# A change to a kernel

A Trainium2 kernel in raw Bass. Each change is traced through the code before it is run; then its result is given, and at the end why.

## The inputs

From the reference program:

~~~python
D_MODEL = 1024
BATCH = 1
SEQ = 256
DEPTH = 2
HEAD_DIM = 64
SWA_Q_HEADS = 8
SWA_KV_HEADS = 2
SWA_WINDOW = 128
SB_HEADS = 8
SB_Q_BLOCK = 128
MOBA_HEADS = 8
MOBA_BLOCK = 256
MOBA_TOPK = 3
MOBA_Q_CHUNK = 16
BRANCH_WIDTH = 512
N_BRANCHES = 3
D_FF = 2816
CONV_WIDTH = 3
ROPE_THETA = 10000.0
RMS_EPS = 1e-6
IN_SIZES = (
    SWA_Q_HEADS * HEAD_DIM, SWA_KV_HEADS * HEAD_DIM, SWA_KV_HEADS * HEAD_DIM,
    SB_HEADS * HEAD_DIM, SB_HEADS * HEAD_DIM, SB_HEADS * HEAD_DIM,
    MOBA_HEADS * HEAD_DIM, MOBA_HEADS * HEAD_DIM, MOBA_HEADS * HEAD_DIM,
    N_BRANCHES * D_MODEL,
)
D_IN = sum(IN_SIZES)
CHUNK = 64
Q_BLOCK = 128
ROPE_BASE = 10000.0
LN_EPS = 1e-5
NEG = -1e30
RET_HEADS = 4
RET_DIM = 64
RET_W = RET_HEADS * RET_DIM
MLA_HEADS = 8
MLA_NOPE = 64
MLA_ROPE = 32
MLA_V = 64
MLA_Q_RANK = 256
MLA_KV_RANK = 128
MLA_W = MLA_HEADS * MLA_V
MLSTM_HEADS = 4
MLSTM_DIM = 64
MLSTM_W = MLSTM_HEADS * MLSTM_DIM
MLSTM_CONV = 4
MIX_W = RET_W + MLA_W + MLSTM_W
TOP_K = 2
def setup_inputs(seed=0):
    out = dict(first_inputs(seed))
    for name, value in second_inputs(seed + 1).items():
        if name != "x":
            out[name + "_2"] = value
    return out
def setup_inputs(seed=0):
    import zlib
    import numpy as np
    out = dict(_drawn_inputs(seed))
    spreads = {}
    factors = {'norm_mix': 2.988,
     'sinks': 4.243,
     'conv_b': 4.336,
     'ret_gn_w_2': 27.938,
     'mla_q_norm_w_2': 8.0,
     'mla_kv_norm_w_2': 8.0,
     'mlstm_conv_b_2': 7.128,
     'mlstm_b_i_2': 24.879,
     'mlstm_gn_w_2': 32.802,
     'ln1_w_2': 3.454,
     'ln1_b_2': 3.196,
     'ln2_w_2': 3.613,
     'ln2_b_2': 3.276}
    for name, (base, spread) in spreads.items():
        noise = np.random.default_rng([zlib.crc32(name.encode()), seed]).standard_normal(out[name].shape)
        drawn = base * np.exp(spread * noise) if base else spread * noise
        out[name] = jnp.asarray(drawn.astype(out[name].dtype))
    for name, factor in factors.items():
        out[name] = (out[name] * factor).astype(out[name].dtype)
    return out
~~~

## The kernel

This version passes the check below. Parts that the changes do not touch are left out, as marked.

~~~python
import itertools
from contextlib import ExitStack, contextmanager
import numpy as np
import concourse.bass as bass
from concourse import mybir
F32 = mybir.dt.float32
F32R = mybir.dt.float32r
I32 = mybir.dt.int32
ALU = mybir.AluOpType
ACT = mybir.ActivationFunctionType
AX = mybir.AxisListType
P = 128
S = 256
TT = S // P
D = 1024
KT = D // P
DEPTH = 2
DH = 64
D_FF = 2816
# ... lines 20 to 26 left out
FF_SUBS = D_FF // 256
# ... lines 28 to 34 left out
class Waits:
# ... lines 36 to 39 left out
        self.chunk = 0
# ... lines 41 to 44 left out
    def next(self, sem, n=1):
        return self._count(sem.name, n, FREE_AT_START.get(sem.name, 0))
# ... lines 47 to 50 left out
    def skip(self, sem, n):
        self._count(sem.name, n, 0)
    def product_done(self, behind=0):
        return self.rings * RAW + (self.chunk - AHEAD - behind)
    @contextmanager
    def repeat(self, count, per, end=lambda: None):
        before, turns, chunk, rings = dict(self.passed), dict(self.turns), self.chunk, self.rings
        with self.engine.Fori(0, count) as i:
            for name, n in per.items():
                if name != "chunks":
                    self.turns[name] = i * n + turns.get(name, 0)
            if per.get("chunks"):
                self.rings = i * (per["chunks"] // RAW) + rings
            yield i
            found = {k: v - before.get(k, 0) for k, v in self.passed.items() if v != before.get(k, 0)}
            if self.chunk != chunk:
                found["chunks"] = self.chunk - chunk
            assert found == per, f"{self.engine.engine}: a turn waits for {found}, not {per}"
        self.passed, self.turns, self.chunk, self.rings = before, turns, chunk, rings
        for name, n in per.items():
            if name == "chunks":
                if type(count) is int:
                    self.chunk = chunk + count * n
                else:
                    self.rings = count * (n // RAW) + rings
            elif type(count) is int:
                self.passed[name] = before.get(name, 0) + count * n
            else:
                self.turns[name] = count * n + turns.get(name, 0)
    def take(self):
        c, self.chunk = self.chunk, self.chunk + 1
# ... lines 82 to 88 left out
SHARED_TABLES = [("ident", P), ("rot64", P), ("cos64", S), ("sin64", S)]
A_TABLES, A_COLS = table_columns(SHARED_TABLES + [
    ("band", S), ("causal", S), ("before01", 3 * P), ("before", 3 * P), ("tri", P), ("ones", P)])
B_TABLES, B_COLS = table_columns(SHARED_TABLES + [
# ... lines 93 to 103 left out
class Memory:
    def __init__(self, nc, ctx):
# ... lines 106 to 113 left out
        self.hT_hi = sb("hT_hi", [P, KT, S], F32R)
        self.hT_lo = sb("hT_lo", [P, KT, S], F32R)
        self.oT_hi = sb("oT_hi", [P, 12, S], F32R)
        self.oT_lo = sb("oT_lo", [P, 12, S], F32R)
# ... lines 118 to 130 left out
        self.bank = [ctx.enter_context(nc.psum_tensor(f"bank{i}", [P, 512], F32))[:] for i in range(8)]
# ... lines 132 to 134 left out
        self.w_used = sem("w_used")
        self.to_act = [sem(f"to_act{i}") for i in range(8)]
        self.to_dve = [sem(f"to_dve{i}") for i in range(8)]
        self.free = [sem(f"bank_free{i}") for i in range(8)]
# ... lines 139 to 210 left out
        self.silu_done = sem("silu_done")
        self.hid = sem("hid")
        self.hid_hi = sem("hid_hi")
        self.hid_ready = sem("hid_ready")
# ... lines 215 to 218 left out
    def tab(self, tables, name, a=0, b=None):
        lo, hi = tables[name]
        return self.tables[:, lo + a:hi if b is None else lo + b]
class Engine:
    def __init__(self, nc, mem, engine, isa, before=None):
        self.nc, self.m, self.eng, self.isa = nc, mem, engine, isa
        self.w = before.w if before else Waits(engine)
class Tensor(Engine):
    def __init__(self, nc, mem, engine, isa, before=None):
        super().__init__(nc, mem, engine, isa, before)
        self.known = set()
        self.coming = {}
    def bank(self, b):
        if b in self.known:
            self.known.remove(b)
        else:
            self.eng.wait_ge(self.m.free[b], self.w.reuse(self.m.free[b]))
        return self.m.bank[b]
    def chunk(self):
        slot, _, number = self.w.take()
        self.eng.wait_ge(self.m.lo_ready, number + 1)
        return self.m.w_hi[:, slot, :], self.m.w_lo[:, slot, :]
# ... lines 241 to 245 left out
    def tile(self, x, k):
        if k in self.coming:
            self.eng.wait_ge(self.m.hT_ready, self.w.next(self.m.hT_ready, self.coming.pop(k)))
# ... lines 249 to 257 left out
    def rows(self, outs, w, width, x, kt, k0, total, col=0, n=512, opened=False, t0=0, ks=None):
        hi, lo = (a[:, 0:kt * width].rearrange("p (k c) -> p k c", k=kt) for a in w)
        for k in range(*(ks or (0, kt))):
            for t, out in enumerate(outs):
                xs = tuple(a[:, (t0 + t) * P:(t0 + t + 1) * P] for a in self.tile(x, k0 + k))
                last = self.three(out, xs,
                                  (hi[:, k, col:col + n], lo[:, k, col:col + n]),
                                  k0 + k == 0 and not opened, k0 + k == total - 1)
        return last
    def zero(self, b):
        bank, zeros = self.bank(b), self.m.zeros[:]
# ... lines 269 to 271 left out
    def used(self, last):
        last.then_inc(self.m.w_used, 1)
    def stay_warm(self, n=WARM):
        bank, zeros = self.bank(0), self.m.zeros[:]
# ... lines 276 to 279 left out
        bank, zeros = self.bank(0), self.m.zeros[:]
# ... lines 281 to 283 left out
    def turn_tokens(self, t, banks, ident):
        m = self.m
        self.eng.wait_ge(m.nat_ready, self.w.next(m.nat_ready))
        for j, b in enumerate(banks):
            bank = self.bank(b)
            for i in range(4):
                last = self.isa.transpose(bank[:, i * P:(i + 1) * P], m.x[:, t, (4 * j + i) * P:(4 * j + i + 1) * P], ident)
            last.then_inc(m.to_act[b], 1)
    def turn_half(self, src, half, banks, ident):
        for j, b in enumerate(banks):
# ... lines 294 to 299 left out
            last.then_inc(self.m.to_act[b], 1)
# ... lines 301 to 303 left out
        bank = self.bank(b)
# ... lines 305 to 308 left out
    def turn_rows(self, src, banks, ident, tiles=KT):
        for j, b in enumerate(banks):
# ... lines 311 to 315 left out
            last.then_inc(self.m.to_act[b], 1)
# ... lines 317 to 319 left out
        bank = self.bank(b)
        last = self.isa.matmul(bank[:, 0:n * S], rot, src, start=True, stop=True)
        last.then_inc(m.to_dve[b], 1)
    def scores(self, b, parts):
        bank = self.bank(b)
# ... lines 325 to 332 left out
        bank = self.bank(b)
# ... lines 334 to 395 left out
class Scalar(Engine):
    def settle(self):
        self.eng.drain()
    def split(self, n=1):
        m = self.m
        for _ in range(n):
            slot, loads, _ = self.w.take()
            self.eng.wait_ge(m.raw_full[slot], loads * 16)
            self.isa.copy(m.w_hi[:, slot, :], m.raw[:, slot, :]).then_inc(m.hi_ready, 1)
# ... lines 405 to 420 left out
    def high_turned(self, banks, hi, scales=None, tiles=range(KT)):
        m = self.m
        for j, b in enumerate(banks):
            self.eng.wait_ge(m.to_act[b], self.w.next(m.to_act[b]))
# ... lines 425 to 429 left out
    def turned_out(self, t, banks):
        m = self.m
        for j, b in enumerate(banks):
            self.eng.wait_ge(m.to_act[b], self.w.next(m.to_act[b]))
            self.isa.copy(m.nat[:, t, 512 * j:512 * j + 512], m.bank[b]).then_inc(m.free[b], 1)
            self.eng.drain().then_inc(m.hT_ready, 1)
    def high_tokens(self, t, banks):
        m = self.m
        for j, b in enumerate(banks):
            self.eng.wait_ge(m.to_act[b], self.w.next(m.to_act[b]))
# ... lines 440 to 459 left out
    def softmax_heads(self, tile0, sinks=False):
# ... lines 461 to 463 left out
        for h in range(8):
            self.eng.wait_ge(m.probs_turned, self.w.next(m.probs_turned))
            self.eng.wait_ge(m.weighed, self.w.reuse(m.weighed))
            self.isa.copy(m.probsT[:, h % 2, :], m.bank[4 + h % 2][:, 0:384]).then_inc(m.pt_ready, 1)
# ... lines 468 to 472 left out
    def oT_high(self, h, tile0, out=(6, 7)):
        m = self.m
        if h % 2:
            self.eng.wait_ge(m.weighed, self.w.next(m.weighed, 2))
            self.isa.copy(m.oT_hi[:, tile0 + h // 2, :], m.bank[out[(h // 2) % 2]][:, 0:S]).then_inc(m.act_hi, 1)
    def probs_out(self, h, bank):
# ... lines 479 to 481 left out
        self.isa.copy(m.probsT[:, h % 2, :], m.bank[bank][:, 0:384]).then_inc(m.pt_ready, 1)
class Vector(Engine):
    def settle(self):
        self.eng.drain()
    def split(self, n=1):
        m = self.m
        for _ in range(n):
            slot, _, number = self.w.take()
            self.eng.wait_ge(m.hi_ready, number + 1)
            self.isa.tensor_tensor(m.w_lo[:, slot, :], m.raw[:, slot, :], m.w_hi[:, slot, :].bitcast(F32),
                                   ALU.subtract).then_inc(m.lo_ready, 1)
    def low_half(self, half, banks, hi, lo, scales=None):
        self.low_turned(banks, hi, lo, scales, range(4 * half, 4 * half + 4))
    def low_turned(self, banks, hi, lo, scales=None, tiles=range(KT)):
# ... lines 496 to 509 left out
    def low_tokens(self, t, banks):
        m = self.m
        for j, b in enumerate(banks):
            self.eng.wait_ge(m.act_hi, self.w.next(m.act_hi))
            at = slice(4 * j, 4 * j + 4), slice(t * P, (t + 1) * P)
            self.isa.tensor_tensor(m.hT_lo[(slice(None), *at)], m.bank[b].rearrange("p (k c) -> p k c", k=4),
                                   m.hT_hi[(slice(None), *at)].bitcast(F32), ALU.subtract).then_inc(m.free[b], 1)
# ... lines 517 to 539 left out
    def turned_by_positions(self, b, tile, n, cos, sin, scratch):
# ... lines 541 to 552 left out
        self.isa.tensor_tensor(dst, dst, tmp, ALU.subtract).then_inc(m.roped, 1)
    def maxima(self, h, mask, first, banks=4):
# ... lines 555 to 612 left out
    def oT_low(self, pair, tile0, out=(6, 7)):
# ... lines 614 to 616 left out
        self.isa.tensor_tensor(m.oT_lo[:, tile0 + pair, :], m.bank[b][:, 0:S],
                               m.oT_hi[:, tile0 + pair, :].bitcast(F32), ALU.subtract).then_inc(m.free[b], 1)
# ... lines 619 to 674 left out
class TensorA(Tensor):
    def layer(self, layer):
        m, w = self.m, self.w
        ident = m.tab(A_TABLES, "ident")
# ... lines 679 to 711 left out
    def two_by_halves(self, banks, src, turn_banks, ident, roots=None):
        m = self.m
        hT, chunks = (m.hT_hi, m.hT_lo), []
        self.coming = dict.fromkeys((0, 2), 1)
        for i, bank in enumerate(banks):
            chunks.append(self.chunk())
            self.turned([bank[:, 0:S], bank[:, S:2 * S]], chunks[i], S, hT, KT, ks=(0, 4))
# ... lines 719 to 721 left out
        self.coming = dict.fromkeys((4, 6), 1)
        for i, (bank, c) in enumerate(zip(banks, chunks)):
            if i and roots is not None:
                self.spread_roots(roots, ident)
            self.used(self.turned([bank[:, 0:S], bank[:, S:2 * S]], c, S, hT, KT, ks=(4, KT)))
    def project_halves(self, ident):
        m = self.m
        merged = (m.oT_hi, m.oT_lo)
        for half in range(2):
            banks = [self.bank(4 + 2 * half), self.bank(5 + 2 * half)]
            for k0, kt in ((0, 4), (4, 2), (6, 2)):
                c = self.chunk()
                if half == 0 and k0 == 0:
                    self.coming = dict.fromkeys((0, 2), 1)
                    self.rows(banks, c, 512, merged, kt, k0, KT, ks=(0, 3))
                    self.eng.wait_ge(m.nat_ready, self.w.next(m.nat_ready))
                    self.turn_half(m.nat, 1, (2, 3), ident)
                    last = self.rows(banks, c, 512, merged, kt, k0, KT, ks=(3, 4))
                    self.coming = dict.fromkeys((4, 6), 1)
                else:
                    last = self.rows(banks, c, 512, merged, kt, k0, KT)
                self.used(last)
# ... lines 744 to 746 left out
    def down_a(self, j, turn=None, by_tokens=False):
        m = self.m
        p = j % 3
        self.eng.wait_ge(m.hid_ready, self.w.next(m.hid_ready))
# ... lines 751 to 753 left out
        c, total = self.chunk(), 2 if j == FF_SUBS - 1 else 3
        hid = (m.oT_hi[:, 2 * p:2 * p + 2, :], m.oT_lo[:, 2 * p:2 * p + 2, :])
        if by_tokens:
            for b, t, col in ((4, 0, 0), (6, 0, 512), (5, 1, 0), (7, 1, 512)):
                last = self.rows([m.bank[b]], c, D, hid, 2, 0, total, col=col, opened=True, t0=t)
                last.then_inc(*((m.w_used, 1) if b == 7 else (m.to_dve[b], 1)))
            return
        last = self.rows([m.bank[4], m.bank[5]], c, D, hid, 2, 0, total, opened=j > 0)
        if j == FF_SUBS - 1:
            last.then_inc(m.to_dve[4], 1)
        for k in range(2):
            last = self.rows([m.bank[6], m.bank[7]], c, D, hid, 2, 0, total, col=512, opened=j > 0, ks=(k, k + 1))
            if turn and k == 0:
                turn()
        self.used(last)
    def feed_forward_a(self, layer, ident):
# ... lines 770 to 773 left out
        for j in range(1, FF_SUBS):
            self.up(j % 2)
            if j >= 2:
                self.down_a(j - 2)
        self.down_a(FF_SUBS - 2)
        last = layer + 1 == DEPTH
        self.down_a(FF_SUBS - 1, None if last else next_layer, by_tokens=last)
    def inputs(self, job):
        m, hT = self.m, (self.m.hT_hi, self.m.hT_lo)
        kind, _, b = job
        if kind == "rows":
            banks = [self.bank(x) for x in b]
            for half in range(2):
                self.used(self.rows(banks, self.chunk(), 512, hT, 4, 4 * half, KT))
            return
        bank, c = self.bank(b), self.chunk()
        if kind == "turned":
            last = self.turned([bank[:, 0:S], bank[:, S:2 * S]], c, S, hT, KT)
        else:
            self.turned([bank[:, 0:S]], c, S, hT, KT)
            for t in range(TT):
                last = self.rows([bank[:, S + t * P:S + (t + 1) * P]], c, S, hT, KT, 0, KT, col=P, n=P, t0=t)
        self.used(last)
    def stick_beside_inputs(self):
        m = self.m
        def logits(h):
# ... lines 800 to 802 left out
            self.isa.matmul(bank[:, S:S + P], k[:, P:S], q[:, P:S], start=False, stop=False,
                            skip_group_check=True).then_inc(m.to_act[h % 4], 1)
        def sums(h):
            bank, lom = m.bank[h % 4], m.probs[:, h % 4, :]
            tri, ones = m.tab(A_TABLES, "tri"), m.tab(A_TABLES, "ones")
# ... lines 808 to 837 left out
    def unit(self, u, base=4):
        m = self.m
        gates = [self.bank(base), self.bank(base + 1)]
        for half in range(2):
            c = self.chunk()
            for part in range(2):
                last = self.rows(gates, c, 512, (m.hT_hi, m.hT_lo), 4, 4 * half, KT, ks=(2 * part, 2 * part + 2))
                if part:
                    self.used(last)
                yield
        outs = [self.bank(base + 2), self.bank(base + 3)]
        branch = tuple(a[:, 4 * (u // 2):4 * (u // 2) + 4, :] for a in (m.oT_hi, m.oT_lo))
        c = self.chunk()
        for part in range(2):
            last = self.rows(outs, c, 512, branch, 4, 0, 4, ks=(2 * part, 2 * part + 2))
            if part:
                self.used(last)
            yield
    def project(self, tiles, x=None):
        m = self.m
        acc = [self.bank(b) for b in (4, 5, 6, 7)]
        k0 = 0
        for kt in tiles:
            c = self.chunk()
            for half in range(2):
                last = self.rows(acc[2 * half:2 * half + 2], c, D, x or (m.hT_hi, m.hT_lo), kt, k0, KT, col=512 * half)
                if half == 0 and k0 + kt == KT:
# ... lines 865 to 873 stand in the diff
        m = self.m
        self.eng.wait_ge(m.hid_ready, self.w.next(m.hid_ready))
        c = self.chunk()
        hid = (m.oT_hi[:, 2 * p:2 * p + 2, :], m.oT_lo[:, 2 * p:2 * p + 2, :])
        total = 2 if last_step else 3
        if last_step:
            for b, t, col in ((4, 0, 0), (6, 0, 512), (5, 1, 0), (7, 1, 512)):
                last = self.rows([m.bank[b]], c, D, hid, 2, 0, total, col=col, opened=True, t0=t)
                last.then_inc(*((m.w_used, 1) if b == 7 else (m.to_dve[b], 1)))
            return
# ... lines 884 to 900 stand in the diff
        self.turned_half(0, (0, 1), m.hT_hi, m.cols(layer, NORM_MIX, 4))
        self.split(1)
        self.squares((0,))
        self.turned_half(1, (2, 3), m.hT_hi, m.cols(layer, NORM_MIX + 4, 4))
        self.squares((1,))
        self.split(7 if layer == 0 else 6)
        self.eng.wait_ge(m.rstd, w.next(m.rstd))
        self.inputs_out(STICK_IN[4])
        self.stick_beside_inputs(4)
        self.softmax_beside(0, True)
        self.softmax_beside(8)
        self.split(2)
        self.gates(1)
        self.split(2)
        self.turned_half(0, (0, 1), m.oT_hi)
        self.split(2)
        self.gates(1)
        self.turned_half(1, (2, 3), m.oT_hi)
        self.split(4)
        self.squares((0,))
        self.turned_half(0, (0, 1), m.hT_hi, m.cols(layer, NORM_FFN, 4))
        self.split(2)
        self.squares((1,))
        self.turned_half(1, (2, 3), m.hT_hi, m.cols(layer, NORM_FFN + 4, 4))
        self.eng.wait_ge(m.rstd, w.next(m.rstd))
        for j in range(FF_SUBS):
            self.split(1 if j in (1, 2) else 2)
            self.hidden(j % 3, 1)
        self.split(1)
    def turned_half(self, half, banks, hi, scales=None):
# ... lines 931 to 938 left out
    def inputs_out(self, job):
        m = self.m
        kind, tile, b = job
        self.eng.wait_ge(m.w_used, self.w.product_done())
# ... lines 943 to 950 left out
    def stick_beside_inputs(self, tile0):
        m = self.m
        def magnitude(h):
            if h >= 4:
                self.settle()
            self.eng.wait_ge(m.to_act[h % 4], self.w.next(m.to_act[h % 4]))
# ... lines 957 to 1028 left out
    def hidden(self, p, ahead=0):
        m = self.m
        self.eng.wait_ge(m.silu_in, self.w.next(m.silu_in))
        g = hidden_gate(m)
        self.isa.activation(g, g, ACT.Silu).then_inc(m.silu_done, 1)
        self.split(ahead)
        self.eng.wait_ge(m.hid, self.w.next(m.hid))
        self.isa.copy(m.oT_hi[:, 2 * p:2 * p + 2, :], hidden_value(m)).then_inc(m.hid_hi, 1)
# ... lines 1037 to 1042 left out
def hidden_gate(m):
    return m.probs[:, :, :].rearrange("p a b -> p (a b)")[:, 0:512]
def hidden_value(m):
    return m.probs[:, :, :].rearrange("p a b -> p (a b)")[:, 512:1024].rearrange("p (a b) -> p a b", a=2)
class VectorA(Vector):
    def layer(self, layer):
# ... lines 1049 to 1051 left out
        cos, sin = m.tab(A_TABLES, "cos64"), m.tab(A_TABLES, "sin64")
        if layer == 0:
            self.low_half(0, (0, 1), m.hT_hi, m.hT_lo, m.cols(layer, NORM_MIX, 4))
        self.split(1)
        self.low_half(1, (2, 3), m.hT_hi, m.hT_lo, m.cols(layer, NORM_MIX + 4, 4))
# ... lines 1057 to 1071 left out
        self.softmax_beside(0, m.tab(A_TABLES, "band"), sinks, (2, 3), None)
        self.softmax_beside(8, m.tab(A_TABLES, "causal"), None, (0, 1), 3)
# ... lines 1074 to 1113 left out
        last = self.isa.tensor_copy(m.roots(0), row)
# ... lines 1115 to 1119 left out
    def scaled_out(self, job, behind=0):
        m = self.m
        _, tile, b = job
        self.eng.wait_ge(m.w_used, self.w.product_done(behind))
# ... lines 1124 to 1132 left out
    def stick_beside_inputs(self, tile0, cos, sin):
        m = self.m
        neg = m.tab(A_TABLES, "before")
        def rope(job):
# ... lines 1137 to 1139 left out
            else:
                self.eng.wait_ge(m.w_used, RAW + self.layer_now * A_LAYER + STICK_CHUNKS + 1 + SOFTMAX_IN.index(job))
# ... lines 1142 to 1204 left out
    def gate_in(self, u, base=4, rows=0):
# ... lines 1206 to 1211 left out
        self.eng.wait_ge(m.w_used, self.w.product_done())
# ... lines 1213 to 1216 left out
    def weigh_rows(self, u, base=4):
        m = self.m
        half = u % 2
        self.eng.wait_ge(m.w_used, self.w.product_done())
# ... lines 1221 to 1229 left out
    def add_half(self, half, products=None):
# ... lines 1231 to 1233 left out
        else:
            self.eng.wait_ge(m.w_used, products)
# ... lines 1236 to 1255 left out
    def hidden(self, p, j, ahead=0):
        m = self.m
        gate = hidden_gate(m).rearrange("p (a b) -> p a b", a=2)
        value = hidden_value(m)
        s = j % 3
        for b, dst, half in ((2 * p, gate, 0), (2 * p + 1, value, 1)):
            self.split(half)
            self.settle()
            if j == 0 and half == 0:
                self.roots_out(2)
            self.eng.wait_ge(m.w_used, self.w.product_done())
            scaled = hidden_scaled(m)
            self.isa.tensor_tensor(by_parts(scaled), by_parts(m.bank[b][:]),
                                   m.roots(0).unsqueeze(1).to_broadcast([P, 2, S]), ALU.mult).then_inc(m.free[b], 1)
            self.settle()
            last = self.conv(scaled, dst, j * 16 + (CONV + 8 * half))
            if half == 0:
                last.then_inc(m.silu_in, 1)
            self.settle()
        self.eng.wait_ge(m.silu_done, self.w.next(m.silu_done))
        self.isa.tensor_tensor(value, value, gate, ALU.mult).then_inc(m.hid, 1)
        self.split(ahead)
        self.eng.wait_ge(m.hid_hi, self.w.next(m.hid_hi))
        self.isa.tensor_tensor(m.oT_lo[:, 2 * s:2 * s + 2, :], value, m.oT_hi[:, 2 * s:2 * s + 2, :].bitcast(F32),
                               ALU.subtract).then_inc(m.hid_ready, 1)
# ... lines 1281 to 1286 left out
START_BANKS, NORMED_BANKS = ((0, 1), (2, 3)), ((6, 7), (4, 5))
# ... lines 1288 to 1319 left out
def by_head(ap, h=4):
    return ap.rearrange("p (h d) -> p h d", h=h)
class TensorB(TensorA):
    def mixer(self):
        m, w = self.m, self.w
        ident = m.tab(B_TABLES, "ident")
        rot64, rot32 = m.tab(B_TABLES, "rot64"), m.tab(B_TABLES, "rot32")
        hT = (m.hT_hi, m.hT_lo)
# ... lines 1328 to 1331 left out
        banks = [self.bank(6)[:, 0:384], self.bank(7)[:, 0:384]]
        first, second = self.chunk(), self.chunk()
        self.coming = {0: 1, 4: 1}
# ... lines 1335 to 1337 left out
        self.coming = {0: 1, 4: 1}
        self.used(self.rows(banks[1:2], first, 384, hT, 4, 0, KT, n=384, t0=1))
        self.used(self.rows(banks[1:2], second, 384, hT, 4, 4, KT, n=384, t0=1))
        bank = self.bank(4)
# ... lines 1342 to 1362 left out
        self.used(self.rows([self.bank(1), self.bank(0)], c, D, ckv, 1, 0, 1, col=512))
# ... lines 1364 to 1371 left out
        bank = self.bank(b)
# ... lines 1373 to 1377 left out
    def latent_heads(self, ident):
        m, w = self.m, self.w
        hT = (m.hT_hi, m.hT_lo)
# ... lines 1381 to 1433 left out
    def states(self, ident):
        m, w = self.m, self.w
        hT = (m.hT_hi, m.hT_lo)
        def decays_in(h):
# ... lines 1438 to 1445 left out
            last.then_inc(m.to_act[M_BANKS[h]], 1)
        def products(acc, chunk, tiles, opened, tokens=range(TT), which=range(4)):
# ... lines 1448 to 1470 left out
        chunk = self.chunk()
# ... lines 1472 to 1474 left out
        self.used(products(acc[1], chunk, LATENT, False, which=(3,)))
        self.coming = dict.fromkeys((0, 6), 1)
# ... lines 1477 to 1492 left out
        banks = [self.bank(6), self.bank(7)]
# ... lines 1494 to 1503 left out
    def route(self):
# ... lines 1505 to 1520 left out
        after, counts = self.bank(3)[:, 0:N_EXP], self.bank(0)[:, 0:N_EXP]
        mm(after, ones, sel[0], start=True, stop=False, skip_group_check=True)
# ... lines 1523 to 1526 left out
        mm(after, below, sel[1], start=False, stop=True, skip_group_check=True).then_inc(m.placed, 1)
# ... lines 1528 to 1530 left out
        for j, b in enumerate((6, 7)):
            self.gather(1, j, m.bank[b]).then_inc(m.to_act[b], 1)
# ... lines 1533 to 1574 left out
    def turn_picks(self):
        m = self.m
        self.eng.wait_ge(m.picks_ready, self.w.next(m.picks_ready))
        bank = self.bank(3)
        for t in range(TT):
            last = self.isa.transpose(bank[:, t * P:(t + 1) * P], picks(m, t), m.tab(B_TABLES, "ident"))
        last.then_inc(m.to_act[3], 1)
# ... lines 1582 to 1591 left out
    def turn_unit_rows(self):
        m = self.m
        banks = [self.bank(b) for b in (6, 7)]
        self.eng.wait_ge(m.x_rows, self.w.next(m.x_rows, 16))
        for k in range(KT):
            last = self.isa.transpose(banks[k // 4][:, (k % 4) * P:(k % 4 + 1) * P], x_rows(m)[:, k * P:(k + 1) * P],
                                      m.tab(B_TABLES, "ident"))
            if k == 3:
                last.then_inc(m.to_act[6], 1)
        last.then_inc(m.to_act[7], 1)
    def rows_up(self, b):
        m = self.m
        bank = self.bank(b)
        for half in range(2):
            self.used(self.rows([bank], self.chunk(), 512, (m.hT_hi, m.hT_lo), 4, 4 * half, KT))
    def turn_hidden(self):
        m = self.m
        self.eng.wait_ge(m.h_rows, self.w.next(m.h_rows))
        bank = self.bank(2)
        for k in range(4):
            last = self.isa.transpose(bank[:, k * P:(k + 1) * P], h_rows(m)[:, k * P:(k + 1) * P],
                                      m.tab(B_TABLES, "ident"))
        last.then_inc(m.to_act[2], 1)
    def rows_down(self, step, between=None, behind=None, ends=None):
        m = self.m
        at = LAST_HIDDEN if step == EXP_STEPS - 1 else 0
        self.eng.wait_ge(m.hid_ready, self.w.next(m.hid_ready))
# ... lines 1619 to 1621 left out
        for c in range(2):
            if between and c:
                between()
            chunk = self.chunk()
            hid = tuple(a[:, at + 2 * c:at + 2 * c + 2, 0:P] for a in (m.oT_hi, m.oT_lo))
            for half in range(2):
                last = self.rows([m.bank[4 + half]], chunk, D, hid, 2, 0, 2 if step == EXP_STEPS - 1 and c else 3,
# ... lines 1629 to 1633 left out
            if ends is None or c == 0:
                self.used(last)
# ... lines 1636 to 1653 left out
class ScalarB(ScalarA):
    def mixer(self, layer):
# ... lines 1656 to 1662 left out
        self.eng.wait_ge(m.w_used, self.w.product_done())
# ... lines 1664 to 1673 left out
        self.eng.wait_ge(m.w_used, self.w.product_done())
# ... lines 1675 to 1679 left out
        self.eng.wait_ge(m.w_used, self.w.product_done())
        self.copy_out(5, [(b_tile(m, RQ, 2), m.bank[5])], m.kq_copied)
        self.eng.wait_ge(m.cols_b_loaded, 16)
        self.high_turned((2, 3), m.oT_hi, par[:, QKV_NORM:QKV_NORM + 3], (8, 9, 10))
        self.split(1)
        self.eng.wait_ge(m.w_used, self.w.product_done())
# ... lines 1686 to 1690 left out
        self.isa.activation(l, l, ACT.Exp, scale=-1.0)
        self.settle()
        self.isa.activation(l, l, ACT.Ln, bias=1.0).then_inc(m.l_ready, 1)
        self.split(1)
        self.eng.wait_ge(m.w_used, self.w.product_done())
# ... lines 1696 to 1698 left out
        self.eng.wait_ge(m.w_used, self.w.product_done())
# ... lines 1700 to 1723 left out
        self.eng.wait_ge(m.w_used, self.w.product_done())
        for t in range(TT):
            self.isa.activation(r_v(m, t), m.bank[4 + t][:, 0:S], ACT.Copy)
            self.isa.activation(v_aug(m, t)[:, :, 0:DH], by_head(m.bank[4 + t][:, S:2 * S]), ACT.Copy) \
# ... lines 1728 to 1732 left out
        w.skip(m.pairs_ready, 4)
# ... lines 1734 to 1737 left out
        for tile in (MQ, MK):
            self.eng.wait_ge(m.conv_in, w.next(m.conv_in))
            self.isa.activation(b_tile(m, tile, 2), b_tile(m, tile, 2), ACT.Silu).then_inc(m.conv_out, 1)
        self.split(1)
        for t in range(TT):
            self.eng.wait_ge(m.to_act[6 + t], w.next(m.to_act[6 + t]))
# ... lines 1744 to 1747 left out
        w.skip(m.pairs_ready, 2)
        self.split(1)
        self.eng.wait_ge(m.w_used, self.w.product_done())
        for t in range(TT):
            self.isa.activation(m.nat[:, t, 512:768], m.bank[4 + t][:, 0:S], ACT.Silu)
# ... lines 1753 to 1756 left out
        self.high_turned((4, 5), m.oT_hi, par[:, GN:GN + 4], OTHERS)
        self.split(2)
    def conv_rows_out(self, b, i):
        m = self.m
        self.eng.wait_ge(m.w_used, self.w.product_done())
        self.isa.activation(conv_rows(m, i), m.bank[b], ACT.Copy).then_inc(m.free[b], 1)
        self.eng.drain().then_inc(m.conv_raw, 1)
    def decays(self, h):
        m = self.m
        bank, e = M_BANKS[h], decays(m, h)
        self.eng.wait_ge(m.to_act[bank], self.w.next(m.to_act[bank]))
        for a, b, t in ((0, S, 0), (S, 384, 1)):
            last = self.isa.activation(e[:, a:b], m.bank[bank][:, a:b], ACT.Exp, scale=-1.0,
                                       bias=m.small[:, AT + 4 * t + h:AT + 4 * t + h + 1])
        last.then_inc(m.free[bank], 1)
        self.eng.drain().then_inc(m.decay_ready, 1)
    def feed_forward(self):
# ... lines 1774 to 1781 stand in the diff
    def hidden(self, p, ahead=0):
        m = self.m
        self.split(1)
        self.settle()
        self.eng.wait_ge(m.w_used, self.w.product_done())
        self.isa.activation(hidden_gate(m), m.bank[2 * p], ACT.Silu).then_inc(m.silu_done, 1)
        self.eng.drain().then_inc(m.free[2 * p], 1)
        self.split(1 + ahead)
        self.eng.wait_ge(m.hid, self.w.next(m.hid))
        self.isa.copy(m.oT_hi[:, 2 * p:2 * p + 2, :], hidden_value(m)).then_inc(m.hid_hi, 1)
    def experts(self):
        m, w = self.m, self.w
        for t in range(TT):
            self.turned_out(t, NORMED_BANKS[t])
# ... lines 1796 to 1802 left out
        self.eng.preload_act_table(ACT.Silu)
        with w.repeat(units, ACT_UNIT):
# ... lines 1805 to 1809 left out
            self.eng.wait_ge(m.w_used, self.w.product_done(1))
            self.eng.wait_ge(m.y_free, self.w.reuse(m.y_free))
            for half in range(2):
                self.isa.copy(y_rows(m)[:, 512 * half:512 * half + 512], m.bank[4 + half]) \
# ... lines 1814 to 1819 left out
        for half in range(2):
            self.eng.wait_ge(m.to_act[4 + half], self.w.next(m.to_act[4 + half]))
            self.isa.copy(y_rows(m)[:, 512 * half:512 * half + 512], m.bank[4 + half]).then_inc(m.y_last, 1)
# ... lines 1823 to 1836 left out
    def picks_out(self):
        m = self.m
        self.eng.wait_ge(m.to_act[3], self.w.next(m.to_act[3]))
        self.isa.copy(m.arena[:, 2 * P:4 * P], m.bank[3][:, 0:2 * P]).then_inc(m.free[3], 1)
        self.eng.drain().then_inc(m.picks_turned, 1)
    def gate_rows(self):
        m = self.m
        self.eng.wait_ge(m.h_rows, self.w.reuse(m.h_rows))
        self.eng.wait_ge(m.w_used, self.w.product_done())
        self.isa.activation(g_rows(m), m.bank[0], ACT.Silu).then_inc(m.silu_done, 1)
        self.eng.drain().then_inc(m.free[0], 1)
    def hidden_turned(self, at=0):
        m = self.m
        self.eng.wait_ge(m.to_act[2], self.w.next(m.to_act[2]))
        self.isa.copy(m.oT_hi[:, at:at + 4, 0:P], by_head(m.bank[2])).then_inc(m.hid_hi, 1)
    def gathered(self):
        m = self.m
        for j, b in enumerate((6, 7)):
            self.eng.wait_ge(m.to_act[b], self.w.next(m.to_act[b]))
            self.isa.copy(m.hT_hi[:, 4 * j:4 * j + 4, 0:P], by_head(m.bank[b])).then_inc(m.act_hi, 1)
def decays(m, h):
    return m.arena[:, B_EXP + (h % 2) * 512:B_EXP + (h % 2) * 512 + 384]
class VectorB(VectorA):
    def normed_start(self):
        m, w = self.m, self.w
        weights = a_tile(m, NORM_FINAL_ROW, 4)
        def summed(t):
            for half in range(2):
                b = FED[t][half]
                if b == 7:
                    self.eng.wait_ge(m.w_used, w.product_done(-1))
# ... lines 1868 to 1894 left out
    def mixer(self, layer):
# ... lines 1896 to 1899 left out
        cos64, sin64 = m.tab(B_TABLES, "cos64"), m.tab(B_TABLES, "sin64")
        cos32, sin32 = m.tab(B_TABLES, "cos32"), m.tab(B_TABLES, "sin32")
# ... lines 1902 to 1923 left out
        self.low_turned((2, 3), m.oT_hi, m.oT_lo, par[:, QKV_NORM:QKV_NORM + 3], (8, 9, 10))
# ... lines 1925 to 1930 left out
        blocks, scale = m.tab(B_TABLES, "blocks"), (DH + 32) ** -0.5
# ... lines 1932 to 1952 left out
        for h in range(4):
# ... lines 1954 to 1956 left out
            decay = m.tab(B_TABLES, "decay", h * S, (h + 1) * S)
# ... lines 1958 to 1961 left out
        ret_rows, cell_rows = ([by_head(m.nat[:, t, a:a + S]) for t in range(TT)] for a in (0, S))
# ... lines 1963 to 1970 left out
        out = [by_head(m.bank[6 + t][:, 0:4 * (DH + 1)]) for t in range(TT)]
# ... lines 1972 to 1987 left out
            self.isa.tensor_tensor(m.nat[:, t, S:2 * S], m.nat[:, t, S:2 * S], m.nat[:, t, 768:D], ALU.mult)
        self.settle()
        self.head_stats(cell_rows)
        for t in range(TT):
            self.isa.tensor_tensor(m.nat[:, t, 0:S], m.nat[:, t, 0:S], m.nat[:, t, 512:768], ALU.mult)
        self.head_norm(lambda t: cell_rows[t], S)
        self.eng.drain().then_inc(m.nat_ready, 1)
        self.split(1)
        self.low_turned((4, 5), m.oT_hi, m.oT_lo, par[:, GN:GN + 4], OTHERS)
        self.split(1)
        if layer:
            self.order_of_experts()
        self.normed_by_tokens(LN1, m.rows_loaded, MIXED, lambda: self.eng.wait_ge(m.w_used, self.w.product_done(-1)),
                              w.chunk - AHEAD + 2, None if layer else NORMED_BANKS[0])
        if layer == 0:
            self.low_tokens(1, NORMED_BANKS[1])
            self.split(2)
    def convolved(self, i, tile, par):
        m = self.m
        self.settle()
        self.eng.wait_ge(m.conv_raw, self.w.next(m.conv_raw))
        self.conv4(conv_rows(m, i), b_tile(m, tile, 2), par[:, CONV4 + 5 * (tile - MQ):CONV4 + 5 * (tile - MQ) + 10])
    def scans(self):
        m, w = self.m, self.w
        r0, r1, r2, r3 = (gate_row(m, i) for i in range(4))
        self.isa.tensor_scalar(m.small[0:4, 11:12], m.small[0:4, 11:12], 0.0, None, ALU.mult)
        self.eng.wait_ge(m.l_ready, w.next(m.l_ready))
        self.isa.tensor_scalar(r0, r0, -1.0, 0.0, ALU.mult, ALU.max)
        self.settle()
        self.isa.tensor_tensor(r0, r0, r1, ALU.add)
        self.settle()
        one = m.tab(B_TABLES, "ones")[0:4, 0:1].to_broadcast([4, S])
# ... lines 2020 to 2025 left out
        self.isa.tensor_tensor(r0, r1, r3, ALU.subtract)
# ... lines 2027 to 2058 left out
    def head_norm(self, rows_of, col):
        m = self.m
        self.eng.wait_ge(m.rstd, self.w.next(m.rstd))
        for t in range(TT):
            for h in range(4):
                i = 4 * t + h
                self.isa.tensor_scalar(m.nat[:, t, col + h * DH:col + (h + 1) * DH], rows_of(t)[:, h, :],
                                       m.small[:, MV + 2 * i:MV + 2 * i + 1], m.small[:, RSTD8 + i:RSTD8 + i + 1],
                                       ALU.subtract, ALU.mult)
        self.settle()
    def normed_by_tokens(self, at, loaded, banks, other_tokens, products, low_banks):
# ... lines 2070 to 2083 left out
        def centered(t):
            self.isa.scalar_tensor_tensor(m.x[:, t, :], m.x[:, t, :], m.small[:, MV + 2 * t:MV + 2 * t + 1],
                                          m.arena[:, at:at + D], ALU.subtract, ALU.mult)
# ... lines 2087 to 2095 left out
        var_of(0)
        self.eng.wait_ge(loaded, w.next(loaded, 16))
        centered(0)
        other_tokens()
        summed(1, 0)
        finished(0)
        self.eng.wait_ge(m.w_used, RAW + products)
        summed(1, 1)
        var_of(1)
        if low_banks:
            self.low_tokens(0, low_banks)
        centered(1)
# ... lines 2108 to 2115 stand in the diff
                              w.chunk - AHEAD + 1, START_BANKS[0])
    def hidden(self, p, ahead=0):
        m = self.m
        self.split(2)
        self.settle()
        self.eng.wait_ge(m.silu_done, self.w.next(m.silu_done))
        self.eng.wait_ge(m.w_used, self.w.product_done())
        self.isa.tensor_tensor(hidden_value(m), hidden_gate(m).rearrange("p (a b) -> p a b", a=2),
                               by_head(m.bank[2 * p + 1], 2), ALU.mult).then_inc(m.hid, 1)
        self.split(ahead)
        self.eng.wait_ge(m.hid_hi, self.w.next(m.hid_hi))
        self.isa.tensor_tensor(m.oT_lo[:, 2 * p:2 * p + 2, :], hidden_value(m), m.oT_hi[:, 2 * p:2 * p + 2, :].bitcast(F32),
                               ALU.subtract).then_inc(m.hid_ready, 1)
        self.eng.drain().then_inc(m.free[2 * p + 1], 1)
    def order_of_experts(self):
        m = self.m
        slots = m.tab(B_TABLES, "slots")
# ... lines 2133 to 2139 left out
        after, better, greater = (expert_pairs(m, i) for i in range(3))
# ... lines 2141 to 2158 left out
    def placed(self, t):
# ... lines 2160 to 2164 left out
        self.isa.scalar_tensor_tensor(picks(m, t), m.tab(B_TABLES, "slots"), 1.0, place[:, 0:1].to_broadcast([P, P]),
# ... lines 2166 to 2168 left out
    def route(self):
# ... lines 2170 to 2174 left out
        slots = m.tab(B_TABLES, "slots")
# ... lines 2176 to 2189 left out
        one = m.tab(B_TABLES, "ones")[:, 0:8]
# ... lines 2191 to 2212 left out
        tt(d, vals[:, 2:4], vals[:, 0:2], ALU.subtract).then_inc(m.d_ready, 1)
    def rows_of_tokens(self):
# ... lines 2215 to 2218 left out
        slots = m.tab(B_TABLES, "slots")
        eights = m.arena[:, ROUTE + 256:ROUTE + 384]
        start, further, rows = eights[:, 0:8], eights[:, 8:16], eights[:, 16:32]
# ... lines 2222 to 2229 left out
        tt(further, further, start, ALU.subtract)
# ... lines 2231 to 2262 left out
    def gathered(self):
        m = self.m
        for j, b in enumerate((6, 7)):
            self.eng.wait_ge(m.act_hi, self.w.next(m.act_hi))
            self.isa.tensor_tensor(m.hT_lo[:, 4 * j:4 * j + 4, 0:P], by_head(m.bank[b]),
                                   m.hT_hi[:, 4 * j:4 * j + 4, 0:P].bitcast(F32), ALU.subtract).then_inc(m.free[b], 1)
        self.eng.drain().then_inc(m.x_here, 1)
    def hidden_rows(self):
        m = self.m
        self.settle()
        self.eng.wait_ge(m.silu_done, self.w.next(m.silu_done))
        self.eng.wait_ge(m.w_used, self.w.product_done())
        self.isa.tensor_tensor(h_rows(m), g_rows(m), m.bank[1], ALU.mult).then_inc(m.h_rows, 1)
        self.eng.drain().then_inc(m.free[1], 1)
    def hidden_turned(self, at=0):
        m = self.m
        self.eng.wait_ge(m.hid_hi, self.w.next(m.hid_hi))
        self.isa.tensor_tensor(m.oT_lo[:, at:at + 4, 0:P], by_head(m.bank[2]), m.oT_hi[:, at:at + 4, 0:P].bitcast(F32),
                               ALU.subtract).then_inc(m.hid_ready, 1)
# ... lines 2282 to 2373 left out
PE_FFN_TURN = {
    "reuse bank_free0": 1, "reuse bank_free1": 1, "reuse bank_free2": 1, "reuse bank_free3": 1,
    "hid_ready": 2, "chunks": 6}
ACT_SWIGLU_TURN = {"hid": 2, "chunks": 6}
DVE_SWIGLU_TURN = {"silu_done": 2, "hid_hi": 2, "chunks": 6}
# ... lines 2379 to 2385 left out
def program(nc, inp, out):
    with ExitStack() as ctx:
# ... lines 2388 to 2390 left out
        def _(sp):
# ... lines 2392 to 2394 left out
            def load(chunk):
                raw, _, number = w.take()
                sp.wait_ge(m.w_used, number + 1)
# ... lines 2398 to 2431 left out
        def _(pool):
# ... lines 2433 to 2436 left out
            for sem in [m.hi_ready, m.lo_ready, m.w_used, m.probs_turned, m.weighed, m.h_rows, m.x_turned, m.y_free] + m.free:
# ... lines 2438 to 2454 left out
            pool.dma_start(m.all_cols[:, 0:DEPTH * B_PARAMS], inp["cols_b"]).then_inc(m.cols_b_loaded, 16)
# ... lines 2456 to 2541 left out
    before = i[:, None] < i[None, :]
# ... lines 2543 to 2545 left out
        ident=np.eye(P), rot64=exchange(DH // 2), cos64=cos, sin64=signed(sin, DH // 2),
        band=np.concatenate([window, causal], 1), causal=np.concatenate([0 * one, causal], 1),
        before01=np.concatenate([before, one, before], 1),
        before=np.concatenate([np.where(before, 0.0, NEG), 0 * one, np.where(before, 0.0, NEG)], 1),
# ... lines 2550 to 2556 left out
def layer_chunks_a(w_in, w_branch, w_out, w_up, w_down):
# ... lines 2558 to 2564 left out
    def rows(w, k=512):
        out.extend(chunk_of(w[a:a + k]) for a in range(0, w.shape[0], k))
# ... lines 2567 to 2579 left out
    def up(j):
        turned(w_up[:, j * S:(j + 1) * S])
        turned(w_up[:, D_FF + j * S:D_FF + (j + 1) * S])
# ... lines 2583 to 2599 left out
    before = i[:, None] < i[None, :]
# ... lines 2601 to 2615 left out
    rows = CH // n
# ... lines 2617 to 2630 left out
    def rows(w, k=512):
        out.extend(chunk_of(w[a:a + k]) for a in range(0, w.shape[0], k))
# ... lines 2633 to 2656 left out
def laid_out(a):
    layers = range(DEPTH)
    chunks = []
# ... lines 2660 to 2696 left out
~~~

## The check

Each version is built for the chip and then run in the instruction-level simulator with its race detector on. The run must end, and the outputs must be finite and agree with the reference within bounds. A version can fail by a data race, a semaphore race, a deadlock, NaN or inf, wrong values, a read of memory that it has not written, or a refusal by the build. The simulator fills memory that was never written with NaN and refuses most reads of bytes that still belong to an earlier tile.

## Change 1, to the kernel above

~~~diff
--- before.py
+++ after.py
@@ -865,9 +865,11 @@
                     last.then_inc(m.to_dve[4], 1)
             self.used(last)
             k0 += kt
-    def up(self, p):
+    def up(self, p, between=lambda: None):
         m = self.m
         for b in (2 * p, 2 * p + 1):
+            if b % 2:
+                between()
             bank = self.bank(b)
             self.used(self.turned([bank[:, 0:S], bank[:, S:2 * S]], self.chunk(), S, (m.hT_hi, m.hT_lo), KT))
     def down(self, p, last_step=False):
@@ -884,17 +886,38 @@
         self.rows([m.bank[4], m.bank[5]], c, D, hid, 2, 0, total, opened=True)
         self.used(self.rows([m.bank[6], m.bank[7]], c, D, hid, 2, 0, total, col=512, opened=True))
     def feed_forward(self):
+        m, ident = self.m, self.m.tab(B_TABLES, "ident")
+        self.turn_tokens(0, NORMED_BANKS[0], ident)
+        chunks, hT = [self.chunk(), self.chunk()], (m.hT_hi, m.hT_lo)
+        banks = [self.bank(b) for b in range(2)]
         for t in range(TT):
-            self.turn_tokens(t, NORMED_BANKS[t], self.m.tab(B_TABLES, "ident"))
-        self.coming = {0: 3, 4: 1}
-        self.up(0)
+            self.coming = {0: 1, 4: 1}
+            for i in range(2):
+                last = self.rows([banks[i][:, t * S:(t + 1) * S]], chunks[i], S, hT, KT, 0, KT, n=S, t0=t)
+                if t:
+                    self.used(last)
+                elif i == 0:
+                    self.turn_tokens(1, NORMED_BANKS[1], ident)
         for b in (4, 5, 6, 7):
             self.zero(b)
-        with self.w.repeat((FF_SUBS - 1) // 2, PE_FFN_TURN):
+        self.up(1, lambda: self.turn_first_hidden(ident))
+        self.down(0)
+        self.up(0)
+        self.down(1)
+        with self.w.repeat((FF_SUBS - 3) // 2, PE_FFN_TURN):
             for p in (1, 0):
                 self.up(p)
                 self.down(1 - p)
         self.down(0, last_step=True)
+    def turn_first_hidden(self, ident):
+        m = self.m
+        self.eng.wait_ge(m.hid, self.w.next(m.hid))
+        bank = self.bank(0)
+        for t in range(TT):
+            for f in range(2):
+                last = self.isa.transpose(bank[:, f * S + t * P:f * S + (t + 1) * P],
+                                          hidden_value(m)[:, t, f * P:(f + 1) * P], ident)
+        last.then_inc(m.to_act[0], 1)
 class ScalarA(Scalar):
     def layer(self, layer):
         m, w = self.m, self.w
@@ -1774,8 +1797,18 @@
         m, w = self.m, self.w
         for t in range(TT):
             self.high_tokens(t, NORMED_BANKS[t])
-        self.hidden(0)
-        with w.repeat((FF_SUBS - 1) // 2, ACT_SWIGLU_TURN):
+        self.split(1)
+        self.settle()
+        self.eng.wait_ge(m.w_used, self.w.product_done())
+        self.isa.activation(hidden_gate(m), m.bank[0], ACT.Silu).then_inc(m.silu_done, 1)
+        self.eng.drain().then_inc(m.free[0], 1)
+        self.split(1)
+        w.skip(m.hid, 1)
+        self.eng.wait_ge(m.to_act[0], w.next(m.to_act[0]))
+        self.isa.copy(m.oT_hi[:, 0:2, :], by_head(m.bank[0], 2)).then_inc(m.hid_hi, 1)
+        self.hidden(1, 1)
+        self.hidden(0, 1)
+        with w.repeat((FF_SUBS - 3) // 2, ACT_SWIGLU_TURN):
             for p in (1, 0):
                 self.hidden(p, 1)
         self.split(1)
@@ -2108,8 +2141,20 @@
         finished(1)
     def feed_forward(self):
         m, w = self.m, self.w
-        self.hidden(0)
-        with w.repeat((FF_SUBS - 1) // 2, DVE_SWIGLU_TURN):
+        self.split(2)
+        self.settle()
+        self.eng.wait_ge(m.silu_done, w.next(m.silu_done))
+        self.eng.wait_ge(m.w_used, w.product_done())
+        self.isa.tensor_tensor(hidden_value(m), hidden_gate(m).rearrange("p (a b) -> p a b", a=2), by_head(m.bank[1], 2),
+                               ALU.mult).then_inc(m.hid, 1)
+        self.eng.drain().then_inc(m.free[1], 1)
+        self.eng.wait_ge(m.hid_hi, w.next(m.hid_hi))
+        self.isa.tensor_tensor(m.oT_lo[:, 0:2, :], by_head(m.bank[0], 2), m.oT_hi[:, 0:2, :].bitcast(F32), ALU.subtract) \
+            .then_inc(m.hid_ready, 1)
+        self.eng.drain().then_inc(m.free[0], 1)
+        self.hidden(1, 1)
+        self.hidden(0, 1)
+        with w.repeat((FF_SUBS - 3) // 2, DVE_SWIGLU_TURN):
             for p in (1, 0):
                 self.hidden(p, 1)
         self.normed_by_tokens(LN2, m.rows2_loaded, FED, lambda: self.eng.wait_ge(m.to_dve[5], w.next(m.to_dve[5])),
~~~

### Trace

1. Hunks in order.
 - `up` gains `between`, called before the odd bank.
 - `TensorB.feed_forward` turns tokens 0 into banks 6 and 7, takes two chunks, takes banks 0 and 1, multiplies token tile by token tile with `rows`, and turns tokens 1 into banks 4 and 5 after the first product. `up(1)` carries `turn_first_hidden`, `down(0)`, `up(0)` and `down(1)` are peeled, and the loop runs 4 times instead of 5.
 - `turn_first_hidden` waits for `hid`, takes bank 0 and raises `to_act[0]`.
 - `ScalarB.feed_forward` writes the first hidden out by hand, skips one `hid`, and copies bank 0 into `oT_hi[:, 0:2, :]`.
 - `VectorB.feed_forward` does the same with `hid`, `hid_hi`, `hid_ready`, `free[0]` and `free[1]`.

2. Layout of the new first products. `rows([banks[i][:, t * S:(t + 1) * S]], chunks[i], S, hT, KT, 0, KT, n=S, t0=t)` views the chunk as 8 tiles of 256 columns, as `turned` does. For t=0 it writes columns 0..255 of the bank, for t=1 columns 256..511, with tokens on partitions. Does the `start` of t=1 harm t=0? The PSUM page of the Trainium skill says that `first_mm` clears bits over the bank and not data. The t=0 group has had its last product by then, so its sums stay.

3. Layout after the turn. `hidden_value(m)[:, t, f*P:(f+1)*P]` goes to `bank[:, f*S + t*P ...]`. For t=1, f=1 that is columns 384..511. `by_head(m.bank[0], 2)` then gives [P, 2, 256] as (f, token), the form of `oT_hi[:, 0:2, :]`. All 512 columns are written before the copy, and the shapes agree.

4. `hT_ready` counts. The old code had `{0: 3, 4: 1}`, 4 in all: two banks for each of two token tiles. The new code has `{0: 1, 4: 1}` twice, also 4. At t=0, i=0 both keys are popped, so i=1 waits for nothing more; at t=1 they are set again. The order t0j0, t0j1, t1j0, t1j1 matches.

5. Chunk counts. PE: 2 + 2 + 1 + 2 + 1 + 4·6 + 1 = 33. ACT: 2 + 3 + 3 + 24 + 1 = 33. DVE: the old code had 3? `hidden(0)` splits 2 with `ahead` 0, so the old sum was 2 + 30; the new one is 2 + 3 + 3 + 24 = 32, the same. Trips: (11 − 3) // 2 = 4. The three counts are unchanged.

6. `hid` and `free` counts. PE takes one `hid`; ACT skips one and takes `to_act[0]`. Bank 0 gets one release from ACT after Silu, taken by `turn_first_hidden`, and one from DVE after the low part, taken by `up(0)`. Bank 1 gets one from DVE, taken by `up(0)`. Could DVE's wait on `hid_hi` and PE's on `hid` form a cycle? PE has the bank 2 product behind it and needs only `hid` and `free[0]`, both issued earlier. No cycle there.

7. When are the first two chunks ready? Call the first chunk of this feed-forward U. PE now issues `turn_tokens(0)`, then `[self.chunk(), self.chunk()]`, each with `wait_ge(m.lo_ready, number + 1)`: `lo_ready` must cover U and U+1. `turn_tokens(1, ...)` stands behind both waits. Formerly both turns came before any chunk wait. The question is whether DVE splits U and U+1 without needing tokens 1 to be turned.

8. DVE order at that place, layer 0: `self.split(1)`, `normed_by_tokens(LN1, ..., w.chunk - AHEAD + 2, NORMED_BANKS[0])`, then `self.low_tokens(1, NORMED_BANKS[1])`, then `self.split(2)`. `low_tokens(1)` waits for `act_hi`, which `high_tokens(1)` raises after `to_act[4]` and `to_act[5]`, raised only by `turn_tokens(1)`. So anything in this `split(2)` depends on the second turn.

9. Which chunks does it split? Let C be `w.chunk` at the call. The last mixer product is awaited as `RAW + C - AHEAD + 2`, which should be RAW + U, so C = U + AHEAD − 2. A second route: the first hidden on DVE splits 2 after this `split(2)` and waits `product_done()` = RAW + C + 4 − AHEAD, which has to cover U and U+1, so RAW + U + 2. That gives C = U + AHEAD − 2 again, and leaves no room for unseen splits between. The pair in question is U + AHEAD − 2 and U + AHEAD − 1. Both needed chunks are split early only if AHEAD is at least 4.

10. Size of AHEAD. Its definition is left out, but is bounded. `per["chunks"] // RAW` counts whole rings for 6 chunks, so RAW is 2, 3 or 6. One slot index serves `raw`, `w_hi` and `w_lo`, each slot 2048 fp32 columns (`rows(..., c, D, hid, 2, ...)`), 8 KiB, so a ring entry costs 24 KiB if the three share no bytes. RAW = 6 then means 144 KiB; `hT` 16, `oT` 24, `x` 8, `nat` 8 make 200 KiB, and `probs` at least 4 KiB makes 204. The tables of B alone hold ident, rot64, cos64, sin64 and 4·256 decay columns, 1792 columns or 7 KiB: 211 KiB on that count, above the 208 KiB that the SBUF page gives as usable, before the arena. On that count RAW is at most 3.

11. Splitting chunk n needs its load, which waits `w_used >= n + 1`, i.e. product n − RAW done. Were AHEAD equal to RAW or more, `product_done()` would ask for nothing beyond the load. It guards real reads of banks, so AHEAD is at most 2.

12. With AHEAD = 2, C = U: the `split(2)` after `low_tokens(1)` is exactly U and U+1. PE stands at `lo_ready` for U; DVE stands in `low_tokens(1)` at `act_hi`; ACT stands in `high_tokens(1)` at `to_act[4]`; `to_act[4]` comes from `turn_tokens(1)`, behind PE's wait. The queues issue in order, so none gets round it. AHEAD of 3 closes the same ring.

13. Forecast: layout, counts and bank releases hold, and the handover of bank 0 is ordered by `hid`, `to_act[0]` and `hid_hi`. The weight-chunk wait ahead of the second turn closes a cycle PE → DVE → ACT → PE on every schedule. The remaining doubt is the unseen value of AHEAD. A hang is expected in the first swiglu feed-forward.

Verdict before the run: it deadlocks (chance of passing: 14 in 100).

### Result

The version deadlocked.

~~~text
DeadlockException: Deadlock detected!
simulate(): machine quiescent with 14 timeline(s) still parked — deadlock:
  Core 0: PE waits for DVE, DVE waits for ACT, ACT waits for PE.
  The program has branches, so an instruction said to be still to come may never run.
  Core 0: PE is stuck at I-13384 (EventSemaphore, just before kernel.py:243): lo_ready (Sem107) is 168 and must be >= 169. DVE I-5366 (TensorTensor, kernel.py:491) would add 1, but comes 4 instructions after I-5360, where DVE is stuck; 114 more instructions would add to it.
  Core 0: DVE is stuck at 
~~~

## Trying a fix

Step 12 found this cycle: PE wants `lo_ready` 169 but reads 168, while DVE's split I-5366 follows its stop I-5360. Splitting before `low_tokens(1)` keeps the overlap. Beside it, PE's new `w.next(m.hid)` likely counts from zero, although two layers of A already raised `hid` 22 times.

~~~diff
--- before.py
+++ after.py
@@ -912,5 +912,5 @@
     def turn_first_hidden(self, ident):
         m = self.m
-        self.eng.wait_ge(m.hid, self.w.next(m.hid))
+        self.eng.wait_ge(m.hid, DEPTH * FF_SUBS + 1)
         bank = self.bank(0)
         for t in range(TT):
@@ -2034,6 +2034,6 @@
                               w.chunk - AHEAD + 2, None if layer else NORMED_BANKS[0])
         if layer == 0:
+            self.split(2)
             self.low_tokens(1, NORMED_BANKS[1])
-            self.split(2)
     def convolved(self, i, tile, par):
         m = self.m
~~~

ACT likely splits both chunks before `high_tokens(0)`, so DVE can split them without the second turn, and PE then reaches `turn_tokens(1)`. Chunk totals stay. The absolute wait, 23, makes the transposes follow DVE's first B product. The risk is a left-out use or reset of `hid`, which would hang PE or let it pass early, or another hidden race in the bank handover. Chance of passing: 77 in 100.

The patched version passed the check.

The pass confirms that splitting ahead of `low_tokens(1)` breaks the cycle; no chip run was made. It cures the fault and keeps the early product. The `hid` wait, tested by no separate run, is not proven needed; its "likely" rests on left-out lines, and it leaves PE's own `hid` count stale. Moving both splits gives up their place behind `low_tokens(1)`. If AHEAD is 3, PE could instead take its second chunk after `turn_tokens(1)`; this was not run.

## Why change 1 failed

The deciding rule is that each queue issues in order, so a wait holds back everything behind it; it comes from the code's order and the message. Before the change both turns preceded every chunk wait of this feed-forward, so this ring did not exist. The cycle is in the semaphores, so a chip would hang too (not run).

The `hid` wait has its own rule: a wait for at least a count passes on increments from an earlier phase. A wait for one would not hold PE until the hidden values were written (not run alone).

The trace in hindsight. The forecast was right, and steps 7, 8, 9 and 12 found the ring.

Step 11, "AHEAD is at most 2", is false: `raw` and `w_lo` share bytes, so step 10's bound on RAW does not hold; RAW is 6 and AHEAD is 3 (their definitions are among the lines left out, so the printed code alone does not show this). So step 12, "exactly U and U+1" and "PE stands at `lo_ready` for U", is false too: by step 9's own formula the pair is U+1 and U+2, and PE waits for U+1. These steps guessed at left-out constants. Step 12's last sentence, that 3 closes the same ring, holds.

Step 13, "counts and bank releases hold" and "ordered by `hid`", is false as to `hid`, which already holds 22 from the first program. Step 6 counts "PE takes one `hid`" without asking what the semaphore held; its "No cycle there" stands. The trace missed this second fault; the patched version waits for 23. That PE's own count of `hid` starts at zero is inferred, since `_count` and parts of PE's program are left out.

To carry over. When a chunk wait moves ahead of a transpose, check that every other queue prepares that chunk before it waits for the transpose. When an engine first waits on a semaphore late in a program, count the increments that earlier phases left on it.
